# A change to a kernel

A Trainium2 kernel in raw Bass. Each change is traced through the code before it is run; then its result is given, and at the end why.

## The inputs

From the reference program:

~~~python
D_MODEL = 1024
BATCH = 1
SEQ = 512
DEPTH = 2
CTX_LEN = 256
GRID_W = 64
EPS = 1e-6
A_WIDTH = D_MODEL // 4
A_HEADS = 4
A_HEAD_DIM = A_WIDTH // A_HEADS
CHUNK = 128
B_WIDTH = D_MODEL // 2
B_HEADS = 4
B_V_DIM = B_WIDTH // B_HEADS
B_QK_DIM = B_V_DIM // 2
ROPE_AXIS_DIM = B_QK_DIM // 2
ROPE_THETA = 10000.0
Q_BLOCK = 128
C_WIDTH = D_MODEL // 4
C_CONV = 31
MIX_WIDTH = A_WIDTH + B_WIDTH + C_WIDTH
QK_COLS = B_HEADS * 2 * B_QK_DIM
COL_A = 0
COL_Q = COL_A + 2 * A_WIDTH
COL_K = COL_Q + QK_COLS
COL_V = COL_K + QK_COLS
COL_C = COL_V + B_WIDTH
IN_COLS = COL_C + 2 * C_WIDTH
D_FF = ((8 * D_MODEL // 3 + 127) // 128) * 128
FFN_CONV = 3
F32 = jnp.float32
HEAD_DIM = 64
A_HEADS_2 = 8
A_KV_HEADS = 2
A_GROUP = A_HEADS_2 // A_KV_HEADS
B_HEADS_2 = 8
NA_ROWS = 8
NA_COLS = 16
MLA_HEADS = 16
MLA_Q_LORA = 768
MLA_KV_LORA = 256
MLA_NOPE_DIM = 64
MLA_ROPE_DIM = 32
MLA_V_DIM = 64
D_FF_2 = 2816
CONV_WIDTH = 3
N_MOD = 6
DEEPNORM_ALPHA = (2 * DEPTH) ** 0.25
def setup_inputs(seed=0):
    out = dict(first_inputs(seed))
    for name, value in second_inputs(seed + 1).items():
        if name != "x":
            out[name + "_2"] = value
    return out
def setup_inputs(seed=0):
    import zlib
    import numpy as np
    out = dict(_drawn_inputs(seed))
    spreads = {}
    factors = {'ln_v_g': 3.447,
     'ln_v_b': 7.989,
     'b_s': 7.976,
     'q_norm_g': 6.572,
     'k_norm_g': 6.123,
     'subln_g': 2.703,
     'conv_b': 8.0,
     'ln_c_g': 4.355,
     'ln_c_b': 8.0,
     'ffn_conv_b': 5.193,
     'ctx_2': 8.0,
     'c_ctx_2': 4.069,
     'l0_q_gain_2': 8.0,
     'l0_k_gain_2': 8.0,
     'l0_rpb_2': 6.536,
     'l0_ln1_b_2': 2.817,
     'l0_conv_b_2': 8.0,
     'l0_ln2_b_2': 2.819,
     'l1_cq_gain_2': 8.0,
     'l1_ckv_gain_2': 8.0,
     'l1_w_uq_2': 5.805,
     'l1_ln1_b_2': 2.945,
     'l1_conv_b_2': 36.073,
     'l1_ln2_b_2': 2.876}
    for name, (base, spread) in spreads.items():
        noise = np.random.default_rng([zlib.crc32(name.encode()), seed]).standard_normal(out[name].shape)
        drawn = base * np.exp(spread * noise) if base else spread * noise
        out[name] = __import__('jax').numpy.asarray(drawn.astype(out[name].dtype))
    for name, factor in factors.items():
        out[name] = (out[name] * factor).astype(out[name].dtype)
    return out
~~~

## The kernel

This version passes the check below. Parts that the changes do not touch are left out, as marked.

~~~python
import math
from contextlib import ExitStack, contextmanager
import numpy as np
import concourse.bass as bass
from concourse import mybir
ALU = mybir.AluOpType
ACT = mybir.ActivationFunctionType
AX = mybir.AxisListType
F32 = mybir.dt.float32
F32R = mybir.dt.float32r
P = 128
D = 1024
DC = D // P
LAT, CTX = 512, 256
TOK = LAT + CTX
NTC = TOK // P
# ... lines 17 to 43 left out
    row, col = (pos // GRID_W).astype(np.float32), (pos % GRID_W).astype(np.float32)
# ... lines 45 to 71 left out
        self.res, self.add, self.square, self.log, self.root, self.sums = res, add, square, log, root, sums
def spans(toks):
    return [(0, LAT), (LAT, CTX)] if toks == TOK else [(0, toks)]
def build(nc, d, out):
# ... lines 76 to 133 left out
                                   Seam([(0, 256), (256, 256)], (0, 1), 2, {1: (0, -1)}, {1: (0, 1)}, {1: (0, 0)}, {1: (0, 3)}, {1: (0, 4)},
                                        {1: (0, 2)}))
            if blk == 0 and l == 0:
                L["ffn"][1][1].seam = Seam([(0, 256), (256, 256), (LAT, CTX)], (0, 2, 1), 2, {1: (0, 5), 2: (0, -1)}, {1: (0, 6), 2: (1, 3)},
                                           {1: (0, 5), 2: (1, 1)}, {1: (0, 7), 2: (1, 5)}, {1: (0, 7), 2: (1, 6)}, {1: (0, 6), 2: (1, 5)})
            layers.append(L)
    n_tiles = sum(x.n for x in lin)
    lin_of = [x for x in lin for _ in range(x.n)]
    kc_of = [x.kc for x in lin for _ in range(x.n)]
    pieces_of = [c if isinstance(c, list) else [(c, P)] for x in lin for c in x.cols]
    ahead_tiles = {x.t0 + 1 for x in lin if x.ahead}
    third_tiles = {x.t0 + 2 for x in lin if x.name == "w_out" and x.lead}
    weight_slot = []
    for t in range(n_tiles):
        weight_slot.append(2 if t in ahead_tiles or t in third_tiles else (t + sum(a < t for a in ahead_tiles)) % 2)
    slot_user = [max((u for u in range(t) if weight_slot[u] == weight_slot[t]), default=None) if weight_slot[t] < 2 else None for t in range(n_tiles)]
    slabs_of = [sum(len(pieces_of[k]) for k in range(t % 2, t + 1, 2)) for t in range(n_tiles)]
    ctx = ExitStack()
    with ctx:
        base = nc.sbuf_base
        arena = ctx.enter_context(nc.sbuf_tensor("arena", [P, (nc.sbuf_usable_end - base - 64) // 4], F32))
        at = [(base + 31) // 32 * 32]
        def place(name, shape, dt=F32, offset=None):
            nbytes = 4 * int(np.prod(shape[1:]))
            if offset is None:
# ... lines 159 to 166 stand in the diff
        HL = place("HL", [P, DC, TOK], F32R)
        big0 = at[0]
        BIG = place("BIG", [P, 22 * TOK])
        big = lambda c: BIG[:, c * TOK:(c + 1) * TOK]
        MH = place("MH", [P, HFF, TOK], F32R, big0)
        ML = place("ML", [P, HFF, TOK], F32R, big0 + HFF * TOK * 4)
        CQH = place("CQH", [P, 6, LAT], F32R, big0)
        CQL = place("CQL", [P, 6, LAT], F32R, big0 + 6 * LAT * 4)
        CKH = place("CKH", [P, 2, TOK], F32R, big0 + 12 * LAT * 4)
        CKL = place("CKL", [P, 2, TOK], F32R, big0 + 12 * LAT * 4 + 2 * TOK * 4)
        RAW = [place(f"RAW{i}", [P, KMAX, P]) for i in range(2)]
        SPH = [place(f"SPH{i}", [P, KMAX, P], F32R) for i in range(2)]
        SPL = [place(f"SPL{i}", [P, KMAX, P], F32R) for i in range(2)]
        pt0 = at[0]
        PT = place("PT", [P, NTC, LAT])
        vt0 = at[0]
        VT = place("VT", [P, NTC, 512])
        TMP = [place(f"TMP{i}", [P, TOK]) for i in range(3)]
        CST = place("CST", [P, CONST_COLS])
        PCOL = place("PCOL", [P, 2, P])
        MODS = [place(f"MOD{i}", [P, 2, 48]) for i in range(2)]
        MUL = place("MUL", [P, 2, 2, DC])
        SC = place("SC", [P, DC, 4])
        SCP = place("SCP", [P, DC, 32])
        SM = place("SM", [P, 40])
# ... lines 192 to 221 left out
        CACC = place("CACC", [P, 2, CONVW], F32, e0)
        WSN = place("WSN", [P, 4, P], F32, e0 + 6272 + 512 * 7)
        WST = place("WST", [P, 4, P], F32, e0 + 6272 + 512)
        BST = place("BST", [P, 2, P], F32, e0 + 6272 + 512 * 5)
        assert 8 * CONVW <= 6272 and 6272 + 512 * 11 <= 4 * TOK * 4
        BIAS = [[place(f"BIAS{r}{i}", [P, 4 * NEAR], F32, at0 + i * 16 * NEAR) for i in range(2)]
                for r, at0 in enumerate((e0, big0 + 2 * TOK * 4))]
        PTR = place("PTR", [P, 2 * NTC, LAT], F32, pt0)
        VRAW = place("VRAW", [P, 4, TOK], F32, vt0)
        VTB = place("VTB", [P, NTC, 512], F32, big0 + 14 * TOK * 4)
        HHF = place("HHF", [P, DC, TOK], F32, hh0)
        HLF = place("HLF", [P, DC, TOK], F32, hh0 + DC * TOK * 4)
        VTG = place("VTG", [P, NTC, P], F32, e0 + 32 * NEAR)
        KSW = TMP[2]
        r0 = big0 + 12 * LAT * 4 + 4 * TOK * 4
        RCQ = place("RCQ", [P, 6, LAT], F32, pt0)
        RTB = place("RTB", [P, 2, LAT], F32, vt0)
        RCK = place("RCK", [P, 2, TOK], F32, vt0 + 8 * LAT + 512)
        QR = [place(f"QR{i}", [P, LAT], F32, r0 + i * LAT * 4) for i in range(4)]
        KR = place("KR", [P, TOK], F32, r0 + 4 * LAT * 4)
        QN = [place(f"QN{i}", [P, LAT], F32, r0 + 4 * LAT * 4 + TOK * 4 + i * LAT * 4) for i in range(2)]
        KN = [place(f"KN{i}", [P, TOK], F32, r0 + 6 * LAT * 4 + (1 + i) * TOK * 4) for i in range(2)]
        EXR = [place(f"EXR{i}", [P, TOK], F32, r0 + 6 * LAT * 4 + (3 + i) * TOK * 4) for i in range(3)]
        VV = HHF[:, 0:3, LAT:TOK]
# ... lines 246 to 252 stand in the diff
        def sem(name):
            return ctx.enter_context(nc.semaphore(name))
        class S:
            hi_ready = sem("hi_ready")
            lo_ready = sem("lo_ready")
            tile_done = sem("tile_done")
            tile_free = sem("tile_free")
            part_done = sem("part_done")
            part_free = sem("part_free")
            const_landed = sem("const_landed")
            ws_landed = sem("ws_landed")
            bst_landed = sem("bst_landed")
            rope_landed = sem("rope_landed")
            swap_landed = sem("swap_landed")
            bias_filled = sem("bias_filled")
            bias_made = sem("bias_made")
            pe_step = sem("pe_step")
            act_step = sem("act_step")
            dve_step = sem("dve_step")
            pool_step = sem("pool_step")
            in_copied = sem("in_copied")
            par_turned = sem("par_turned")
            par_copied = sem("par_copied")
            c_ready = sem("c_ready")
# ... lines 277 to 293 left out
            rs_ready = sem("rs_ready")
            rs_done = sem("rs_done")
            rs_free = sem("rs_free")
            mean_in = sem("mean_in")
            mean_done = sem("mean_done")
            centered = sem("centered")
            h_mid = sem("h_mid")
            h_hi = sem("h_hi")
            h_ready = sem("h_ready")
            alpha_done = sem("alpha_done")
            gains_ready = sem("gains_ready")
            token_var = sem("token_var")
            inverse_ready = sem("inverse_ready")
            sq_single = sem("sq_single")
            squares_in = sem("squares_in")
            token_squares = sem("token_squares")
            shift_squared = sem("shift_squared")
            shift_copied = sem("shift_copied")
            shifted = sem("shifted")
            var_ready = sem("var_ready")
            x_done = sem("x_done")
            turned = sem("turned")
            turn_free = sem("turn_free")
            qk_ready = sem("qk_ready")
            mix_in = sem("mix_in")
            mix_hi = sem("mix_hi")
            mix_ready = sem("mix_ready")
            s_done = sem("s_done")
            max_ready = sem("max_ready")
            exp_done = sem("exp_done")
            t_done = sem("t_done")
            pt_ready = sem("pt_ready")
            pt_dve = sem("pt_dve")
            r_pool = sem("r_pool")
            pool_weighed = sem("pool_weighed")
            dve_weighed = sem("dve_weighed")
            qrp_landed = [sem("qrp_landed0"), sem("qrp_landed1")]
            sub_in = sem("sub_in")
            rope_free = sem("rope_free")
            sig_done = sem("sig_done")
            ffn_conv = sem("ffn_conv")
            ffn_tap = sem("ffn_tap")
            ffn_silu = sem("ffn_silu")
            ffn_mid = sem("ffn_mid")
            ffn_hi = sem("ffn_hi")
            ffn_lo = sem("ffn_lo")
            lam_in = sem("lam_in")
            lam_done = sem("lam_done")
            lam_exp = sem("lam_exp")
            kv_in = sem("kv_in")
            cq_ready = sem("cq_ready")
            bias_free = sem("bias_free")
            hd_ready = sem("hd_ready")
            out_turned = sem("out_turned")
            out_copied_dve = sem("out_copied_dve")
            out_copied_act = sem("out_copied_act")
# ... lines 350 to 378 left out
        block = ctx.enter_context(nc.Block())
        def positive(value):
            return not isinstance(value, int) or value > 0
        class Walk:
            def __init__(self, eng):
                self.eng = eng
                self.made, self.taken = {}, {}
# ... lines 386 to 389 left out
            def one(self, sem, at=None):
                if at is None:
                    self.made[sem] = self.made.get(sem, 0) + 1
                    at = self.made[sem]
                self.last = (sem, at)
                return 1
# ... lines 396 to 541 left out
        def attention_groups(L):
# ... lines 543 to 546 left out
            def add_group(kind, seq, **k):
                q0, nq, j0, nj = seq
                groups.append(dict(q0=q0, nq=nq, j0=j0, nj=nj, kind=kind, **k))
            if blk == 0:
                slots = [18, 19, 20, 21, "T0", "T1", 2, 3]
                for h in range(4):
                    for seq in seqs:
                        add_group("diff", seq, slots=slots, maps=[(big(4 + h), big(8 + h), r) for r in halves],
                                  v=[lambda j, h=h: VT[:, j, h * P:(h + 1) * P]], rows=[slice(0, P)], dst=4 + h)
            elif l == 0:
                slots = ["T0", "T1", 5, "H4", "H5", "H6"]
                for p in range(4):
                    for seq in seqs:
                        add_group("plain", seq, slots=slots, maps=[(big(p), big(4) if p // 2 == e else KSW, halves[e]) for e in range(2)],
                                  v=[lambda j, p=p: VTG[:, j, 64 * (p // 2):64 * (p // 2) + 64]] * 2, rows=halves, dst=p)
                for p in range(4):
                    for seq in seqs:
                        add_group("plain" if seq[0] else "near", seq if seq[0] else (0, LAT, 0, 4), pair=p,
                                  slots=[0, 1] + ([5 + p, 9 + p] if p else ["H7", "L7"]) + ["T0", "T1", "T2", 5],
                                  maps=[(big(6 + p), big(10 + p), halves[e]) for e in range(2)],
                                  v=[lambda j, c=64 * (2 * p + e): VTB[:, j, c:c + 64] for e in range(2)], rows=halves, dst=4 + p)
            else:
                slots = ["T0", "T1", "T2", "E0", "E1", "E2"]
                for p in range(8):
                    add_group("mla", seqs[0], slots=slots, pair=p, rows=halves, dst=p,
                              v=[lambda j, p=p, e=e: VTP[p % 2][:, j // 2, P * (j % 2) + 64 * e:P * (j % 2) + 64 * e + 64] for e in range(2)])
            return groups
        before = dict(steps=0, rounds=0, act=0, dve=0, halves=0, pool=0, weighed=0)
        read = [(0, 0), (0, 0)]
        class Attention:
# ... lines 577 to 582 stand in the diff
                    self.steps += [(G, [u]) for u in range(NTC - 2)] if G["nq"] == LAT else [(G, [0, 1])]
                self.n = len(self.steps) + self.lag + 1
                self.late = L.get("late")
                self.pieces = {} if self.mla else {-1: (0,), 0: (1,), 1: (2, 3)} if self.diff else {-1: (0,), 0: (1, 2, 3)}
                self.evac_at = max(self.pieces, default=None)
                self.mix_at = {2: 0, 3: 1, 4: 6, 5: 7} if self.diff else {}
                self.tiles = {}
                if self.mla:
                    for n in range(len(self.steps)):
                        if n % 4 > 0 and n // 4 < 7:
                            self.tiles[n] = L["heads"][n // 4 + 1][n % 4 - 1]
                count = dict(rounds=before["rounds"], act=before["act"], dve=before["dve"])
                self.turned, self.copied = {}, {}
                self.by_pool, self.by_dve = [], []
                pool_n, dve_n = before["pool"], before["weighed"]
                for G, _ in self.steps:
                    pool_n += 2 if G["kind"] == "near" else 1
                    dve_n += 0 if G["kind"] == "near" else 1
                    self.by_pool.append(pool_n)
                    self.by_dve.append(dve_n)
                before.update(pool=pool_n, weighed=dve_n)
                def new(kind, act, dve, **k):
                    r = dict(kind=kind, n=count["rounds"], act=act, dve=dve, bank_act=read[-2][0], bank_dve=read[-2][1], **k)
                    count["rounds"] += 1
                    count["act"] += act
# ... lines 608 to 611 left out
                def turn_v(p):
                    return [new("v", True, False, pair=p, j0=j0, nj=nj) for j0, nj in ((0, 4), (4, 2))]
                self.first = turn_v(0) if self.mla else []
                self.rounds = []
                turned = 1
                for n in range(self.n):
                    m, c = n - self.lag, n - self.lag - 1
                    rr = []
                    if 0 <= m < len(self.steps):
                        G, blocks = self.steps[m]
                        chunks = [(e, j, b) for e in range(len(G["v"])) for j in range(G["nj"]) for b in range(len(blocks))]
                        size = 3 if len(chunks) == 6 else 4
                        parts = [chunks[k:k + size] for k in range(0, len(chunks), size)]
                        for k, part in enumerate(parts):
                            on_dve = not self.diff and (k == (1 if self.mla else 0) or k == 2 and m % 2 == 0)
                            rr.append(("p", not on_dve, on_dve, dict(step=m, chunks=part)))
                    out = 0 <= c < len(self.steps) and self.closes(c)
                    if self.diff and n > self.lag and not out and turned < 4:
                        rr += [("v", True, False, dict(pair=turned, j0=j0, nj=nj)) for j0, nj in ((0, 4), (4, 2))]
                        turned += 1
                    if out:
                        rr.insert(2 if self.mla else len(rr), ("o", True, not self.diff, dict(step=c)))
# ... lines 634 to 641 left out
                    if self.mla and 0 < n < len(self.steps) and n % 4 == 0:
# ... lines 643 to 648 left out
            def side(self, n, e):
                return 2 * (self.base["steps"] + n) + e
            def sides_end(self):
                return self.side(len(self.steps), 0)
            def step(self, n):
                return self.base["steps"] + n
            def weighed_by_pool(self, n, e):
                return e == 0 or self.steps[n][0]["kind"] == "near"
            def slot(self, n, e):
                slots = self.steps[n][0]["slots"]
                return SLOTS[slots[(2 * n + e) % len(slots)]]
            def slot_turned(self, n, e):
                m = n - len(self.steps[n][0]["slots"]) // 2
                return self.turned[m, e] if m >= 0 else 0
            def half_of(self, n):
                return self.base["halves"] + sum(self.closes(m) for m in range(n))
            def ring_cols(self, n):
                blocks = self.steps[n][1]
                at = 256 * (self.half_of(n) % 2) + P * (blocks[0] % 2)
                return slice(at, at + P * len(blocks))
            def out_parts(self, n, x, c):
                G, blocks = self.steps[n]
                if G["kind"] == "near":
                    return [(slice(P * (u % 2), P * (u % 2) + P), grid_block(x[:, c, 0:LAT], u)) for u in (blocks[-1] - 1, blocks[-1])]
                return [(slice(0, 256), x[:, c, self.out_cols(n)])]
            def out_cols(self, n):
# ... lines 675 to 684 stand in the diff
            def probs(self, n, e, b=0):
                G, blocks = self.steps[n]
                nk = G["nj"] * P
                ex = self.slot(n, e)
                if self.mla:
                    return ex[:, 0:nk].rearrange("p (h k) -> p h k", h=2)
                return ex[:, b * nk:(b + 1) * nk]
        def top_col(n, e, b=0, k=1):
            at = 4 * (n % 2) + 2 * e + b
            return ATT[:, at:at + k]
        def sum_col(n, e, b=0, k=1):
            at = 8 + 4 * (n % 2) + 2 * e + b
            return ATT[:, at:at + k]
        def inverse_col(n, e, b=0, k=1):
            at = 16 + 4 * (n % 4) + 2 * e + b
            return ATT[:, at:at + k]
        for L in layers:
            L["attention"] = Attention(L)
        def strips(r):
            out = []
            for e in range(2):
                k = [i for i, c in enumerate(r["chunks"]) if c[0] == e]
                if k:
                    out.append((e, sorted({r["chunks"][i][1] for i in k}), k[0]))
# ... lines 709 to 722 left out
        def _(sp):
# ... lines 724 to 768 left out
            def load_biases(A):
# ... lines 770 to 772 left out
                sp.wait_ge(S.s_done, A.side(near[0], 1) + 1)
# ... lines 774 to 808 left out
        def _(pool):
# ... lines 810 to 830 left out
            def attention(A):
                if A.mla:
# ... lines 833 to 835 left out
                for n, (G, blocks) in enumerate(A.steps):
                    nk = G["nj"] * P
                    for e in range(2):
                        if A.weighed_by_pool(n, e):
                            pool.wait_ge(S.r_pool, A.by_pool[n] - (1 if G["kind"] == "near" and e == 0 else 0))
                            for b in range(len(blocks)):
                                ex = A.slot(n, e)[:, b * nk:(b + 1) * nk]
                                last = pool.tensor_scalar(ex, ex, inverse_col(n, e, b), None, ALU.mult)
                            last.then_inc(S.pool_weighed, 1)
                    if A.mla and n % 4 == 1 and 1 <= n // 4 < 7:
                        p = n // 4 + 1
                        pool.wait_ge(S.hd_ready, p // 2 + 1)
                        pool.wait_ge(S.s_done, A.side(4 * (p - 1), 0))
# ... lines 849 to 851 left out
            stage_tokens(d["ctx"][0], CTX // P, LAT // P)
# ... lines 853 to 925 left out
        def _(pe):
# ... lines 927 to 937 left out
            def keep_clock(n, bank):
                for _ in range(n):
                    mm(bank[:, 0:P], IDENT, IDENT, True, True)
# ... lines 941 to 1090 left out
            def mixer_job(li, L, job):
# ... lines 1092 to 1122 left out
                elif kind == "turn":
                    use_stat(li, job)
                    if name[0] == "G":
                        c, nj = 2 + int(name[1]), T // P
                        pe.wait_ge(S.gmlp_ready, 2 * li + int(name[1]) + 1)
                    else:
                        c, nj = 12, NTC
                        pe.wait_ge(S.tile_free, L["w_in"].t0 + L["order"].index(c) + 1)
                    for j in range(nj):
# ... lines 1132 to 1142 left out
            def turn_tokens(j0, n, first):
                pe.wait_ge(S.x_landed[j0 > 0], 16 * first)
                rs_read()
                for j in range(j0, j0 + n):
                    if before := w.seen(S.in_copied, 1, 2):
                        pe.wait_ge(S.in_copied, before)
                    ps = (STAT, AUX)[j % 2]
                    for c in range(DC):
                        last = pe.transpose(ps[:, c * P:(c + 1) * P], XSTG[:, j * D + c * P:j * D + (c + 1) * P], IDENT)
# ... lines 1152 to 1158 left out
            def norm_parts(toks, center, chunk, full=True, summed=False):
                def statistics(n, grp):
# ... lines 1161 to 1181 left out
                    w.made[S.sq_used] = w.made.get(S.sq_used, 0) + len(squares)
# ... lines 1183 to 1194 left out
            def norm(groups, toks, center, chunk, full=True, summed=False):
                rs_read()
                statistics, broadcast = norm_parts(toks, center, chunk, full, summed)
                n0 = w.made.get(S.rs_done, 0)
# ... lines 1199 to 1231 left out
            def turn_chunks(batches):
                rs_read()
                for b in batches:
                    if before := w.seen(S.turn_free, 1, 2):
                        pe.wait_ge(S.turn_free, before)
                    ps = (STAT, AUX)[turns[0] % 2]
                    turns[0] += 1
                    for k, (src, n, rows) in enumerate(b):
                        last = pe.transpose(ps[:, k * n:(k + 1) * n], src, IDENT[rows, rows])
# ... lines 1241 to 1244 left out
            def attention(A, L):
# ... lines 1246 to 1250 left out
                def turn(r):
                    bank_free(r)
                    bank = turn_bank(r)
                    if r["kind"] == "p":
                        m = r["step"]
                        nk = A.steps[m][0]["nj"] * P
                        sides = {e for e, _, _ in r["chunks"]}
                        if A.diff:
                            pe.wait_ge(S.dve_weighed, A.by_dve[m])
                        elif A.steps[m][0]["kind"] == "near":
                            pe.wait_ge(S.pool_weighed, A.by_pool[m] - (0 if 1 in sides else 1))
                        else:
                            if 0 in sides:
                                pe.wait_ge(S.pool_weighed, A.by_pool[m])
                            if 1 in sides:
                                pe.wait_ge(S.dve_weighed, A.by_dve[m])
                        for k, (e, j, b) in enumerate(r["chunks"]):
                            at = b * nk + j * P
                            last = pe.transpose(bank[:, k * P:(k + 1) * P], A.slot(m, e)[:, at:at + P], IDENT)
                    else:
                        pe.wait_ge(S.tile_free, (L["heads"][r["pair"]][2] if A.mla else A.late).t0 + 1)
                        for k in range(r["nj"]):
                            j = r["j0"] + k
                            v = VV[:, j // 2, P * (j % 2):P * (j % 2) + P] if A.mla else big(12 + r["pair"])[:, j * P:(j + 1) * P]
                            last = pe.transpose(bank[:, k * P:(k + 1) * P], v, IDENT)
                    last.then_inc(S.t_done, 1)
                def scores(n, part):
# ... lines 1278 to 1297 stand in the diff
                                last = mm(ps[:, part * nk:(part + 1) * nk], qt[rows, a:a + P], kt[rows, k0:k0 + nk], True, True)
                            if part == 1:
                                last.then_inc(S.s_done, 1)
                        return
                    p, u = G["pair"], blocks[0]
                    if part == 0 and u == 0:
                        pe.wait_ge(S.qrp_landed[p % 2], 32 * (p // 2 + 1))
                        pe.wait_ge(S.tile_free, max(x.t0 for x in L["heads"][p][:2]) + 1)
                    for half in range(2):
                        keys = slice(384 * half, 384 * half + 384)
                        for e in range(2):
                            o = A.scores(n, e)[:, half, :]
                            if part == 0:
                                rows = slice(64 * e, 64 * e + 64)
                                mm(o, QN[p % 2][rows, u * P:(u + 1) * P], KN[p % 2][rows, keys], True, False)
                            else:
                                g = 2 * half + e
                                rows = slice(32 * g, 32 * g + 32)
                                last = mm(o, QRP[p % 2][rows, u // 2, P * (u % 2):P * (u % 2) + P], KR[rows, keys], False, True)
                                if half:
                                    last.then_inc(S.s_done, 1)
                def values(r):
                    G, blocks = A.steps[r["step"]]
                    bank_free(r)
                    pe.wait_ge(S.pt_ready, A.copied[r["step"]][0])
                    pe.wait_ge(S.pt_dve, A.copied[r["step"]][1])
                    at = 256 * (A.half_of(r["step"]) % 2)
                    if G["kind"] == "near":
# ... lines 1326 to 1328 left out
                        for u in (blocks[-1] - 1, blocks[-1]):
                            a = P * (u % 2)
                            for j in range(2):
                                for e, rows in enumerate(G["rows"]):
                                    last = mm(turn_bank(r)[rows, a:a + P], G["v"][e](near_values(u, j)), PTR[:, NTC * e + j, at + a:at + a + P],
                                              False, j == 1 and u == blocks[-1])
                        last.then_inc(S.t_done, 1)
                        return
                    for j in range(G["nj"]):
                        for e, rows in enumerate(G["rows"]):
                            last = mm(turn_bank(r)[rows, 0:256], G["v"][e](G["j0"] + j), PTR[:, NTC * e + j, at:at + 256],
                                      j == 0, j == G["nj"] - 1)
# ... lines 1341 to 1344 left out
                if A.mla:
# ... lines 1346 to 1354 left out
                for n in range(A.n):
# ... lines 1356 to 1368 left out
                    if A.mla:
                        for r in rr[2:]:
                            step(r)
                    if n < 3:
                        keep_clock(((13, 0, 0) if A.mla else (0, 0, 7) if A.diff else (0, 8, 0))[n], STAT if A.mla else AUX)
# ... lines 1374 to 1376 left out
                    if not A.mla:
                        for r in rr[2:]:
                            step(r)
                pe.wait_ge(S.exp_done, A.sides_end())
# ... lines 1381 to 1393 left out
            for li, L in enumerate(layers):
# ... lines 1395 to 1472 left out
                if blk == 0:
# ... lines 1474 to 1479 left out
                    m0 = w.made.get(S.rs_done, 0)
# ... lines 1481 to 1491 left out
                else:
                    key_sums, key_spread = norm_parts(TOK, False, lambda c: RCK[:, c, :])
                    query_sums, query_spread = norm_parts(LAT, False, lambda c: RCQ[:, c, :])
                    n0 = w.made.get(S.rs_done, 0)
# ... lines 1496 to 1556 left out
        def _(act):
# ... lines 1558 to 1604 left out
            def column_root(toks, dim, full):
                e, cols, std = norm_cols(w.made.get(S.std_ready, 0), toks, full)
# ... lines 1607 to 1612 left out
            def square_single(src, toks):
                if before := w.seen(S.sq_used, 1, 2):
                    act.wait_ge(S.sq_used, before)
                slot = w.made.get(S.sq_ready, 0) % 2
# ... lines 1617 to 1653 left out
            def rms_seam(x, shift):
# ... lines 1655 to 1669 left out
                def root(n):
                    a, m = seam.parts[n]
                    act.wait_ge(S.act_step, w.made[S.act_step])
# ... lines 1673 to 1751 left out
            def read_turns(dsts, n):
                for dst, cnt in dsts:
                    act.wait_ge(S.turned, w.seen(S.turned))
                    ps = (STAT, AUX)[turns[0] % 2]
                    turns[0] += 1
                    act.wait_ge(*w.last)
                    act.activation(dst, ps[:, 0:cnt * n].rearrange("p (j n) -> p j n", n=n), ACT.Copy)\
                        .then_inc(S.turn_free, w.one(S.turn_free))
            def attention(A, L, begin=None, mixed=None):
                def read_turn(r):
                    act.wait_ge(S.t_done, r["n"] + 1)
                    bank = turn_bank(r)
                    if r["kind"] == "p":
                        m = r["step"]
                        at = A.ring_cols(m)
                        size = at.stop - at.start
                        for e, js, k in strips(r):
                            src = bank[:, k * P:k * P + len(js) * size].rearrange("p (j n) -> p j n", n=size)
                            last = act.activation(PTR[:, NTC * e + js[0]:NTC * e + js[-1] + 1, at], src, ACT.Copy)
                    elif r["kind"] == "v":
                        p, j0, nj = r["pair"], r["j0"], r["nj"]
                        if A.diff:
                            last = act.activation(VT[:, j0:j0 + nj, p * P:(p + 1) * P], bank[:, 0:nj * P].rearrange("p (j n) -> p j n", n=P), ACT.Copy)
                        else:
                            last = act.activation(VTP[p % 2][:, j0 // 2:(j0 + nj) // 2, :],
                                                  bank[:, 0:nj * P].rearrange("p (a n) -> p a n", n=256), ACT.Copy)
                    else:
                        c = A.steps[r["step"]][0]["dst"]
                        if A.diff:
                            last = act.activation(big(c)[:, A.out_cols(r["step"])], bank[:, 0:256], ACT.Copy)
                        else:
                            for cols, dst in A.out_parts(r["step"], HH, c):
                                last = act.activation(dst, shaped(bank[:, cols], dst), ACT.Copy)
                    last.then_inc(S.pt_ready, 1)
                def exps(n, e):
                    G, blocks = A.steps[n]
                    if A.slot_turned(n, e):
                        act.wait_ge(S.t_done, A.slot_turned(n, e))
                    act.wait_ge(S.max_ready, A.side(n, e) + 1)
                    for b in range(len(blocks)):
                        ex, ps, top, total = A.probs(n, e, b), A.scores(n, e, b), top_col(n, e, b), sum_col(n, e, b)
                        last = act.activation(ex, ps, ACT.Exp, bias=top, accum_out=total)
                    last.then_inc(S.exp_done, 1)
                def read_tile(n):
                    x, p = A.tiles[n], n // 4 + 1
                    split_next(x.t0)
                    act.wait_ge(S.tile_done, x.t0 + 1)
                    if x.name == "q_nope":
                        act.activation(QN[p % 2][:, :], STAT[:, 0:LAT], ACT.Copy, scale=MLA_SCALE).then_inc(S.tile_free, 1)
                    elif x.name == "k_nope":
                        act.activation(KN[p % 2][:, :], STAT[:, 0:TOK], ACT.Copy).then_inc(S.tile_free, 1)
                    else:
                        act.activation(VV, STAT[:, 0:TOK].rearrange("p (a n) -> p a n", a=3), ACT.Copy).then_inc(S.tile_free, 1)
                for r in A.first:
                    read_turn(r)
                def read_outs(n):
                    for r in A.rounds[n]:
                        if r["kind"] == "o":
                            read_turn(r)
                for n in range(A.n):
                    early = [r for r in A.rounds[n][:2] if r["act"] and r["kind"] == "p"]
                    late = [r for r in A.rounds[n][2:] if r["act"] and r["kind"] == "p"]
                    if A.mla:
                        for r in early:
                            read_turn(r)
                    if n < len(A.steps):
                        exps(n, 0)
                    if not A.mla:
# ... lines 1820 to 1825 left out
                    if A.mla:
# ... lines 1827 to 1848 left out
                if not A.mla:
                    read_outs(A.n - 1)
                act.wait_ge(S.pt_ready, A.end["act"])
                w.last = (S.exp_done, A.sides_end())
# ... lines 1853 to 1857 left out
            for li, L in enumerate(layers):
# ... lines 1859 to 1878 left out
                def copy_tokens(j, ps):
                    act.wait_ge(S.in_turned_tile, w.seen(S.in_turned_tile))
                    act.wait_ge(*w.last)
                    act.activation(X[:, :, j * P:(j + 1) * P], ps[:, :].rearrange("p (c n) -> p c n", n=P), ACT.Copy)\
# ... lines 1883 to 1908 left out
                if blk == 0:
# ... lines 1910 to 1924 left out
                    def read_stat(job, dst):
                        act.wait_ge(S.stat_written, stat_use(li, job) + 1)
                        nj = NTC if job[5] == "V" else T // P
                        act.activation(dst, STAT[:, 0:nj * P].rearrange("p (j n) -> p j n", n=P), ACT.Copy).then_inc(S.stat_read, 1)
# ... lines 1929 to 1953 left out
                    def mixed(c):
# ... lines 1955 to 1957 left out
                        act.wait_ge(S.act_step, w.made[S.act_step])
                        act.activation(HH[:, c, 0:T], big(10 + c)[:, 0:T], ACT.Copy).then_inc(S.mixed_hi, 1)
                    def evac(j, t, s):
# ... lines 1961 to 1963 left out
                        ps = LIN[s % 2][:, 0:toks]
                        if 4 <= c < 12:
                            name = f"{'K' if c >= 8 else 'Q'}{c % 4}"
                            square_of(name, [LIN[s % 2]])
                            act.activation(big(c)[:, 0:toks], ps, ACT.Identity, scale=par(li, "kg" if c >= 8 else "qg"))\
                                .then_inc(S.tile_free, w.one(S.tile_free, t + 1))
                        else:
                            act.activation(big(c)[:, 0:toks], ps, ACT.Gelu_apprx_tanh if c < 4 else ACT.Copy)\
# ... lines 1972 to 2161 left out
            for j, half in ((3, 0), (2, 1), (3, 1)):
                act.wait_ge(S.out_turned, half + 1)
                o, ps = out_half(j, half)
                act.activation(o, ps, ACT.Copy).then_inc(S.out_copied_act, 1)
        @block.vector
        def _(dve):
# ... lines 2168 to 2424 left out
                dve.tensor_tensor(x, x, cos, ALU.mult).then_inc(S.dve_step, w.one(S.dve_step))
                dve.wait_ge(*w.last)
                dve.tensor_tensor(x, x, tmp[:, 0:LAT], ALU.add).then_inc(S.dve_step, w.one(S.dve_step))
            def attention(A, L, begin=None, mixed=None):
                def read_turn(r):
                    dve.wait_ge(S.t_done, r["n"] + 1)
                    bank = turn_bank(r)
                    if r["kind"] == "p":
                        at = A.ring_cols(r["step"])
                        size = at.stop - at.start
                        for e, js, k in strips(r):
                            src = bank[:, k * P:k * P + len(js) * size].rearrange("p (j n) -> p j n", n=size)
                            last = dve.tensor_copy(PTR[:, NTC * e + js[0]:NTC * e + js[-1] + 1, at], src)
                    else:
                        dve.wait_ge(S.pt_ready, r["act_done"])
                        c = A.steps[r["step"]][0]["dst"]
                        for (cols, lo), (_, hi) in zip(A.out_parts(r["step"], HL, c), A.out_parts(r["step"], HH, c)):
                            last = dve.tensor_tensor(lo, shaped(bank[:, cols], lo), hi.bitcast(F32), ALU.subtract)
                    last.then_inc(S.pt_dve, 1)
                def maxima(n, late=()):
                    G, blocks = A.steps[n]
                    u = blocks[0]
                    if G["kind"] == "near" and u == 0:
                        dve.wait_ge(S.bias_landed[G["pair"] % 2], 512 * (G["pair"] // 2 + 1))
                    for e in range(2):
                        if e:
                            for r in late:
                                read_turn(r)
                        dve.wait_ge(S.s_done, A.side(n, e) + 1)
                        if G["kind"] == "near":
                            ps = A.scores(n, e)
                            b = BIAS[G["pair"] % 2][e][:, NEAR * u:NEAR * u + NEAR]
                            ctx_top, all_top = ATT[:, 32 + e:33 + e], ATT[:, 34 + e:35 + e]
                            dve.tensor_reduce(ctx_top, ps[:, NEAR:2 * NEAR], AX.X, ALU.max).then_inc(S.dve_step, w.one(S.dve_step))
                            dve.wait_ge(*w.last)
                            dve.tensor_tensor_reduce(out=ps[:, 0:NEAR], in0=ps[:, 0:NEAR], in1=b, scale=1.0, scalar=ctx_top,
                                                     op0=ALU.add, op1=ALU.max, accum_out=all_top)\
                                .then_inc(S.bias_free, w.one(S.bias_free))
                            dve.wait_ge(*w.last)
# ... lines 2464 to 2470 stand in the diff
                                .then_inc(S.max_ready, 1)
                def invert(n, e):
                    G, blocks = A.steps[n]
                    k = len(blocks)
                    dve.wait_ge(S.exp_done, A.side(n, e) + 1)
                    total, inverse = sum_col(n, e, 0, k), inverse_col(n, e, 0, k)
                    done = S.r_pool if A.weighed_by_pool(n, e) else S.dve_step
                    dve.reciprocal(inverse, total).then_inc(done, w.one(done))
                def weigh(n):
                    G, blocks = A.steps[n]
                    nk, k = G["nj"] * P, len(blocks)
                    invert(n, 1)
                    if G["kind"] == "near":
                        return
                    dve.wait_ge(*w.last)
                    if A.diff:
                        dve.tensor_scalar(inverse_col(n, 1, 0, k), inverse_col(n, 1, 0, k), LAM[:, 5:6], None, ALU.mult)\
                            .then_inc(S.dve_step, w.one(S.dve_step))
                        return
                    for b in range(k):
                        ex = A.slot(n, 1)[:, b * nk:(b + 1) * nk]
                        last = dve.tensor_scalar(ex, ex, inverse_col(n, 1, b), None, ALU.mult)
                    last.then_inc(S.dve_weighed, 1)
                def subtract_maps(n):
                    G, blocks = A.steps[n]
                    nk = G["nj"] * P
                    dve.wait_ge(*w.last)
                    dve.wait_ge(S.pool_weighed, A.by_pool[n])
                    for b in range(len(blocks)):
                        p0, p1 = (A.slot(n, e)[:, b * nk:(b + 1) * nk] for e in range(2))
# ... lines 2501 to 2509 left out
                for n in range(A.n):
                    early = [r for r in A.rounds[n][:2] if r["dve"] and r["kind"] == "p"]
                    late = [r for r in A.rounds[n][2:] if r["dve"] and r["kind"] == "p"]
                    if A.mla:
# ... lines 2514 to 2549 left out
                if not A.mla:
# ... lines 2551 to 2648 left out
            for li, L in enumerate(layers):
# ... lines 2650 to 2693 left out
                if blk == 0:
# ... lines 2695 to 2752 left out
                    def gate(c):
                        nj = T // P
# ... lines 2755 to 2757 left out
                        dve.tensor_tensor(g.rearrange("p (j n) -> p j n", n=P), STAT[:, 0:T].rearrange("p (j n) -> p j n", n=P), BST[:, c:c + 1, :].to_broadcast([P, nj, P]), ALU.add)\
# ... lines 2759 to 2896 left out
                for half in range(2):
                    up, dn = L["ffn"][half]
                    f0 = half * HFF
                    def gate_or_val(j, t, s):
                        f = j // 2
                        dve.wait_ge(S.tile_done, t + 1)
                        ps = up_place(up, j, s)
                        if j % 2 == 0:
# ... lines 2905 to 2907 left out
                            for k, da, sa in ((0, 1, 0), (2, 0, 1)):
                                sp = spans(T)
                                dve.wait_ge(*w.last)
                                for n, (a, m) in enumerate(sp):
# ... lines 2912 to 2914 left out
                                    dve.scalar_tensor_tensor(out=g[:, a + da:a + da + m - 1], in0=ps[:, a + sa:a + sa + m - 1], scalar=tap(k), in1=g[:, a + da:a + da + m - 1], op0=ALU.mult, op1=ALU.add)\
# ... lines 2916 to 2918 left out
                        else:
                            dve.wait_ge(S.ffn_silu, w.seen(S.ffn_silu))
                            dve.wait_ge(*w.last)
                            dve.tensor_tensor(TMP[1][:, 0:T], TMP[0][:, 0:T], ps[:, 0:T], ALU.mult)\
# ... lines 2923 to 2981 left out
            for j, half in ((0, 0), (1, 0), (2, 0), (0, 1), (1, 1)):
                dve.wait_ge(S.out_turned, half + 1)
                o, ps = out_half(j, half)
                dve.tensor_copy(o, ps).then_inc(S.out_copied_dve, 1)
# ... lines 2986 to 3005 left out
~~~

## The check

Each version is built for the chip and then run in the instruction-level simulator with its race detector on. The run must end, and the outputs must be finite and agree with the reference within bounds. A version can fail by a data race, a semaphore race, a deadlock, NaN or inf, wrong values, a read of memory that it has not written, or a refusal by the build. The simulator fills memory that was never written with NaN and refuses most reads of bytes that still belong to an earlier tile. The race detector takes semaphore waits and drains, with what follows from them, as order. Queue order serves between TensorE's matmuls and transposes, except in the row-tile case below; on another engine it does not order a compute instruction's write after an earlier compute instruction's read, whatever the distance. It also counts as data races, when nothing orders them, two engines on one PSUM bank and 32-partition quadrant, reads included; two matmuls from different row tiles of one tiling mode into one bank and quadrant; and two Pool instructions in which different Q7 cores both read or both write the same 16 partitions, the cores being counted from each operand's start partition. A wait on an engine's compute instruction covers its earlier compute instructions. Most reads of SBUF or PSUM bytes last written under another tensor's name are refused, padding included.

## Change 1, to the kernel above

~~~diff
--- before.py
+++ after.py
@@ -159,8 +159,6 @@
                 offset = at[0]
                 at[0] += (nbytes + 31) // 32 * 32
             return nc.alloc_sbuf_tensor_at(name, shape, dt, offset=offset)
-        def bank(name):
-            return ctx.enter_context(nc.psum_tensor(name, [P, 1024], F32))
         X = place("X", [P, DC, TOK])
         hh0 = at[0]
         HH = place("HH", [P, DC, TOK], F32R)
@@ -246,7 +244,8 @@
         QRP = [HLF[:, 2 * i:2 * i + 2, LAT:TOK] for i in range(2)]
         VTP = [X[:, 3 * i:3 * i + 3, LAT:TOK] for i in range(2)]
         assert 12 * LAT * 4 + 4 * TOK * 4 + 6 * LAT * 4 + 6 * TOK * 4 <= 22 * TOK * 4
-        PS = [bank(f"PS{i}") for i in range(4)]
+        PSUM = ctx.enter_context(nc.psum_tensor("PSUM", [P, 4096], F32))
+        PS = [PSUM[:, 1024 * i:1024 * i + 1024] for i in range(4)]
         LIN = PS[0:2]
         STAT, AUX = PS[2], PS[3]
         biasd = nc.dram_tensor("bias_rows", (64, 120 * 32), F32, kind="Internal").ap()
@@ -577,6 +576,7 @@
             def __init__(self, L):
                 self.diff, self.mla = L["blk"] == 0, L["blk"] == 1 and L["l"] == 1
                 self.lag = 3 if self.diff else 2
+                self.pairs = not self.mla
                 self.base = dict(before)
                 self.steps = []
                 for G in attention_groups(L):
@@ -675,10 +675,18 @@
                 G, blocks = self.steps[n]
                 at = G["q0"] + P * (blocks[-1] - 1)
                 return slice(at, at + 256)
+            def score_place(self, n, e):
+                G, blocks = self.steps[n]
+                size = G["nj"] * P * len(blocks)
+                if not self.mla:
+                    at = 1536 * (n % 2) + (768 if size == TOK else 1024) * e
+                else:
+                    at = 1024 * ((2 * n + e) % 3)
+                return PSUM[:, at:at + max(size, 512)]
             def scores(self, n, e, b=0):
                 G, blocks = self.steps[n]
                 nk = G["nj"] * P
-                ps = PS[e] if self.mla else PS[(2 * n + e) % 3]
+                ps = PS[e] if self.mla else self.score_place(n, e)
                 if self.mla:
                     return ps[:, :].rearrange("p (h k) -> p h k", h=2)[:, :, 0:nk // 2]
                 return ps[:, b * nk:(b + 1) * nk]
@@ -1278,20 +1286,22 @@
                     G, blocks = A.steps[n]
                     ring = 2 if A.mla else 3
                     at = G["q0"] + blocks[0] * P
+                    if part == 0 and A.pairs and A.side(n, 0) >= 2:
+                        pe.wait_ge(S.exp_done, A.side(n, 0) - 2)
                     for e in range(2):
-                        if part == 0 and A.side(n, e) >= ring:
+                        if part == 0 and not A.pairs and A.side(n, e) >= ring:
                             pe.wait_ge(S.exp_done, A.side(n, e) - ring + 1)
                     if not A.mla:
                         for e in range(2):
                             qt, kt, rows = G["maps"][e]
-                            ps = PS[(2 * n + e) % 3]
+                            ps = A.score_place(n, e)
                             nk = G["nj"] * P
                             if G["kind"] == "near":
                                 a = NEAR * part
                                 keys = kt[rows, LAT:TOK] if part else near_keys(kt[rows, 0:LAT], blocks[0])
                                 last = mm(ps[:, a:a + NEAR], qt[rows, at:at + P], keys, True, True)
                             elif nk == TOK:
-                                a, m = ((0, 512), (512, 256))[part]
+                                a, m = ((256, 512), (0, 256))[1 - part] if A.pairs and e else ((0, 512), (512, 256))[part]
                                 last = mm(ps[:, a:a + m], qt[rows, at:at + P], kt[rows, a:a + m], True, True)
                             else:
                                 k0, a = G["j0"] * P, at + part * P
@@ -2464,7 +2474,7 @@
                             dve.tensor_scalar(top_col(n, e), all_top, -1.0, None, ALU.mult).then_inc(S.max_ready, 1)
                         elif len(blocks) == 2:
                             nk = G["nj"] * P
-                            both = PS[(2 * n + e) % 3][:, 0:2 * nk].rearrange("p (b k) -> p b k", b=2)
+                            both = A.score_place(n, e)[:, 0:2 * nk].rearrange("p (b k) -> p b k", b=2)
                             dve.tensor_reduce(top_col(n, e, 0, 2), both, AX.X, ALU.max, negate=True).then_inc(S.max_ready, 1)
                         else:
                             dve.tensor_reduce(top_col(n, e), A.scores(n, e), AX.XY if A.mla else AX.X, ALU.max, negate=True)\
~~~

### Trace

1. The diff, hunk by hunk.
 - Hunk 1 drops `bank(name)`, the allocator of [P, 1024] PSUM tensors.
 - Hunk 2 allocates one `PSUM` of [P, 4096] F32 and makes `PS[i]` a 1024-column view of it; LIN, STAT and AUX keep their indices.
 - Hunk 3 sets `self.pairs = not self.mla`.
 - Hunk 4 adds `score_place` (step and side to PSUM columns), and `scores` uses it outside mla.
 - Hunk 5 (PE) gives paired layers one wait on `exp_done` per step, moves the destination, and changes the column split of side 1 for nk == TOK.
 - Hunk 6 (DVE) makes the two-block maximum read `score_place`.

2. Space and views. 4096 fp32 columns are 16 KiB per partition, which is all 8 banks of 512 columns, the same total as four [P, 1024] tensors. PS[0] covers banks 0-1, PS[1] 2-3, PS[2] 4-5 and PS[3] 6-7. Slices such as `LIN[s % 2][:, 0:toks]` start at the same bank as before. Any left-out caller of `bank(...)` as a function cannot be seen; the printed uses are a local variable of that name. No fault follows from these lines.

3. Addresses by hand. For size == TOK (768):
 - even n, e=0: columns 0-767, bank 0 and the lower half of bank 1;
 - even n, e=1: columns 768-1535, the upper half of bank 1 and bank 2;
 - odd n, e=0: 1536-2303, bank 3 and the lower half of bank 4;
 - odd n, e=1: 2304-3071, the upper half of bank 4 and bank 5.
 For size 512 (near, or two blocks of nk 256), the sides start at 0 and 1024, or at 1536 and 2560, each one whole bank. Banks 6-7 stay outside scores. The mla branch of `score_place` is never reached from the printed callers.

4. Does any score matmul cross a bank? With nk == TOK, e=0 writes (0,512) and then (512,256): bank 0, then bank 1 lower. For e=1, `((256, 512), (0, 256))[1 - part]` gives (0,256) at part 0, columns 768-1023, bank 1 upper, and (256,512) at part 1, columns 1024-1535, bank 2. Odd n shifts by three whole banks. Every output lies in one bank, and the key columns `kt[rows, a:a + m]` match the destination, so the values are right. Each matmul is a single group with both flags True, so clearing the bits of bank 1 for one side does not hurt the data of the other.

5. Does PE still write bank 1 while DVE reads side 0? The queue order over the two parts is e0 bank 0, e1 bank 1 upper, e0 bank 1 lower with `last.then_inc(S.s_done, 1)`, then e1 bank 2. DVE's `dve.wait_ge(S.s_done, A.side(n, e) + 1)` for e=0 covers the first three, since the Trainium skill's TensorE page states that matmuls complete in program order. The remaining matmul touches bank 2 only, while side 0 is in banks 0-1. This is what the swapped split buys, and it holds.

6. Reuse across steps. The new wait is `pe.wait_ge(S.exp_done, A.side(n, 0) - 2)`. With base 0: n=0 has none; n=1 waits for 0; n=2 waits for 2, so both sides of step 0 are exponentiated before banks 0-2 are rewritten; n=7 waits for 12, which is both sides of step 5. ACT's exponentials follow `max_ready`, so the maxima of those sides are covered as well. ACT can reach exps of step n-2 without scores of step n, so no cycle appears here.

7. Do the two reading engines meet in the shared bank? Take n=0 in a TOK step of the diff layer.
 DVE in `maxima(0)`:
 - waits for s_done 1, reduces columns 0-767, increments `max_ready` to 1;
 - for e=1 runs any `late` turns, waits for s_done 2, and reduces `A.scores(0, 1)`, columns 768-1535, banks 1 and 2.
 ACT in `exps(0, 0)`:
 - `act.wait_ge(S.max_ready, A.side(n, e) + 1)`, value 1;
 - `act.activation(ex, ps, ACT.Exp, ...)` reads columns 0-767, banks 0 and 1.
 Once `max_ready` is 1, both the Exp of side 0 and the maximum of side 1 may run. Both take all 128 partitions of bank 1.

8. Is there an order by another route? For ACT before DVE, DVE would need something that follows exp_done 1 at step 0. The s_done 2 it waits for comes from a PE part-1 matmul, and PE's only printed exp_done wait for step n is side(n,0)-2, which covers steps up to n-2. The `late` turns wait for `t_done` of transposes of step n-lag, older than step n; at n=0 there are none with kind "p". For DVE before ACT, ACT would need max_ready 2, yet `exps(n, 0)` asks for 1. `invert` does wait on exp_done, but for a step's own side after its maxima. The body of `maxima` is fully printed together with the diff context, and holds no exp_done wait. The two reads are unordered.

9. Is a read against a read a fault? The check counts two engines on one bank and quadrant, reads included. The Trainium skill's PSUM page also measures a ScalarE read with a VectorE read on one bank × quadrant as a `PSUM_COLLISION`, even at disjoint columns. The old mapping `PS[(2 * n + e) % 3]` put the two sides in separate bank pairs, so the overlap of step 7 was harmless there.

10. Middle and last trips. In an odd TOK step, the Exp of side 0 reads banks 3-4 and the maximum of side 1 reads banks 4-5: bank 4 collides. Near and two-block steps use whole separate banks, 0 against 2 or 3 against 5, and are clean. The mla layer keeps PS[0] and PS[1] and is clean. The lines that define `seqs` are left out, but the `elif nk == TOK` branch outside mla and the `size == TOK` case serve latent queries over all 768 tokens, in diff and in plain groups.

11. Other places. The DVE view `both` spans 2*nk = 512 columns of a 512-column slice, in bounds. ACT's two-block read uses `ps[:, b * nk:(b + 1) * nk]` inside the same bank, behind the same `max_ready`. The entry to attention from earlier users of LIN and STAT depends partly on left-out lines, which are not guessed at.

12. Weighing. Values, bounds and the PE waits hold. The one fault found is the middle bank shared by two sides whose readers, ACT Exp of side 0 and DVE maximum of side 1, nothing orders. It should arise from the first full-key step on, and the durations make real overlap likely, since both start at about the moment side 0's maximum ends. The forecast is a data race reported as a PSUM bank conflict, ahead of any comparison of values.

Verdict before the run: it fails with a data race (chance of passing: 4 in 100).

### Result

The version failed with a data race.

~~~text
PsumBankConflict: PSUM bank conflict (core 0): PE WRITE(PSUM) and the earlier PE WRITE(PSUM) both use PSUM bank 1, partitions 0-31, and nothing orders them: the earlier instruction is PE instruction #1289 and engine PE is only synchronized with PE instructions through #1271. PSUM collision: two Tensor Engine matmuls from different row tiles (stationary operands at SBUF partitions 64 and 0, tiling mode 64x128) write the same PSUM bank quadrant (partitions 0-127 and 0-127) without ordering. The PE array runs different row tiles of one tiling mode concurrently; on trn2 this is NRT error 1004 (PSUM_COLLISION) at 4 or more fp32 columns per matmul and silently wrong sums at 1-2 columns.
Prior Instruction I-3476 :  PE Matmult out=[dt.float32@PSUM_set+768:[[4096, 128], [1, 256]]] in=[dt.float32@BIG_52_set+1087488:[[16896, 64], [1, 256]], dt.float32@BIG_52_set+1084416:[[16896, 64], [1, 128]]] start_tensor_calc=True stop_tensor_calc=True tile_size=(64, 128) tile_position=(64, 0) 
Current Instruction I-3477 :  PE Matmult out=[dt.float32@PSUM_set+512:[[4096, 128], [1, 256]]] in=[dt.float32@BIG_52_set+6656:[[16896, 64], [1, 256]], dt.float32@BIG_52_set+3072:[[16896, 64], [1, 128]]] start_tensor_calc=True stop_tensor_calc=True tile_size=(64, 128) tile_position=(0, 0)  update:S[s_done]++1
~~~

## Trying a fix

I-3476 is side 1 of part 0: row tile 64, columns 768-1023. I-3477 is side 0 of part 1: row tile 0, columns 512-767. The message puts both in bank 1, with PE ordered only through #1271. `score_place` starts side 1 at 768, so a TOK step shares its middle bank, and queue order does not serve across row tiles. Removing the sharing would give up two buffered steps in six banks. PE therefore needs a completion wait between these matmuls; a semaphore of its own leaves other counts alone. The same sharing, in bank 4 on odd steps too, leaves ACT's Exp of side 0 beside DVE's maximum of side 1, as trace step 7 found. DVE must wait for that Exp; making ACT wait for both maxima could close a cycle through the `late` turns.

~~~diff
--- before.py
+++ after.py
@@ -267,4 +267,5 @@
             bias_made = sem("bias_made")
             pe_step = sem("pe_step")
+            mid_written = sem("mid_written")
             act_step = sem("act_step")
             dve_step = sem("dve_step")
@@ -1303,5 +1304,10 @@
                             elif nk == TOK:
                                 a, m = ((256, 512), (0, 256))[1 - part] if A.pairs and e else ((0, 512), (512, 256))[part]
+                                if part == 1 and e == 0:
+                                    pe.wait_ge(S.mid_written, w.made[S.mid_written])
                                 last = mm(ps[:, a:a + m], qt[rows, at:at + P], kt[rows, a:a + m], True, True)
+                                if part == 0 and e == 1:
+                                    w.made[S.mid_written] = w.made.get(S.mid_written, 0) + 1
+                                    last.then_inc(S.mid_written, 1)
                             else:
                                 k0, a = G["j0"] * P, at + part * P
@@ -2462,4 +2468,6 @@
                                 read_turn(r)
                         dve.wait_ge(S.s_done, A.side(n, e) + 1)
+                        if e and A.pairs and G["nj"] * P == TOK:
+                            dve.wait_ge(S.exp_done, A.side(n, 0) + 1)
                         if G["kind"] == "near":
                             ps = A.scores(n, e)
~~~

Side 0's second matmul now waits for side 1's first, and side 1's maximum follows side 0's Exp, so both shared-bank overlaps close. Side 0's Exp needs only its own maximum and older turns, so the printed lines show no cycle. The new semaphore has one increment and one wait per TOK step. The remaining risks are a cycle through left-out ACT work ahead of that Exp, and a hidden conflict where attention begins or ends; a pass is more likely than not. Chance of passing: 75 in 100.

The patched version passed the check.

The pass confirms the three hunks together. None was tested alone, so the DVE wait is not proven by the run, and the patched version was not run on a chip. The patch cures the fault: both waits stand on completed accesses of the shared bank. It gives up the overlap of side 0's Exp with side 1's maximum in TOK steps. The cycle that "could" arise through the `late` turns rests on left-out ACT lines. The printed lines show no other place to mend.

## Why change 1 failed

The deciding rule stands in the message, the check and the Trainium skill's PSUM page: different row tiles of one tiling mode may not write one bank and quadrant unordered, and queue order does not serve there. Before the change, `PS[(2 * n + e) % 3]` gave each side two banks of its own. A chip would be harmed: the PSUM page measures error 1004 at 4 or more fp32 columns per matmul, and here there are 256.

The trace in hindsight. Outcome right, reported cause missed. The finding of steps 7 to 9, ACT's Exp of side 0 against DVE's maximum of side 1 in the shared bank, is a different pair. By the printed waits it is also unordered, but no run shows it alone; the patched version orders it with a wait on `exp_done`. Step 4 looked at bank 1's two writers only for bit clearing and never asked about row tiles. False is step 12: the PE waits do not all hold, since none separates the two writers. Its forecast of a data race reported as a PSUM bank conflict came true, but with PE against PE, not the two readers. Step 2 left unseen callers of `bank(...)` open; the build got past them. Step 11's left-out entry waits cannot be read, but the patched version passed with them as they are.

To carry over. When PSUM regions are packed so that two matmul streams write one bank and quadrant, compare the start partitions of their stationary operands: different row tiles of one tiling mode need an order that rests on completion, such as a semaphore wait, even back to back on one queue. Check the readers of the shared bank separately.
